# A change to a kernel

A Trainium2 kernel in raw Bass. Each change is traced through the code before it is run; then its result is given, and at the end why.

## The inputs

From the reference program:

~~~python
D_MODEL = 2048
BATCH = 1
SEQ = 256
DEPTH = 1
N_META = 16
CHUNK = 128
Q_BLOCK = 128
RET_HEADS = 8
RET_QK_DIM = 128
RET_V_DIM = 128
MLA_HEADS = 8
MLA_NOPE = 128
MLA_ROPE = 64
MLA_V = 128
MLA_Q_RANK = 512
MLA_KV_RANK = 256
D_MIX = RET_HEADS * RET_V_DIM + MLA_HEADS * MLA_V
IN_SIZES = (RET_HEADS * RET_QK_DIM, RET_HEADS * RET_QK_DIM, RET_HEADS * RET_V_DIM,
            RET_HEADS * RET_V_DIM, MLA_Q_RANK, MLA_KV_RANK, MLA_ROPE)
D_IN = sum(IN_SIZES)
D_FF = 5632
ROPE_THETA = 10000.0
EPS = 1e-6
kernel_name = "hymba_retnet_mla_macaron_sandwich"
_drawn_inputs = setup_inputs
def setup_inputs(seed: int = 0) -> dict:
    key = jax.random.key(seed)
    ks = jax.random.split(key, 24)
    L = DEPTH
    return {
        "x": jax.random.normal(ks[0], (BATCH, SEQ, D_MODEL), jnp.float32),
        "meta_tokens": jax.random.normal(ks[1], (N_META, D_MODEL), jnp.float32),
        "ffn1_pre_norm": _gain(ks[2], (L, D_MODEL)),
        "ffn1_w_gate": _normal(ks[3], (L, D_MODEL, D_FF), D_MODEL),
        "ffn1_w_up": _normal(ks[4], (L, D_MODEL, D_FF), D_MODEL),
        "ffn1_w_down": _normal(ks[5], (L, D_FF, D_MODEL), D_FF),
        "ffn1_post_norm": _gain(ks[6], (L, D_MODEL)),
        "mix_pre_norm": _gain(ks[7], (L, D_MODEL)),
        "w_in": _normal(ks[8], (L, D_MODEL, D_IN), D_MODEL),
        "ret_group_norm": _gain(ks[9], (L, RET_HEADS * RET_V_DIM)),
        "mla_q_norm": _gain(ks[10], (L, MLA_Q_RANK)),
        "mla_w_uq": _normal(ks[11], (L, MLA_Q_RANK, MLA_HEADS * (MLA_NOPE + MLA_ROPE)), MLA_Q_RANK),
        "mla_kv_norm": _gain(ks[12], (L, MLA_KV_RANK)),
        "mla_w_uk": _normal(ks[13], (L, MLA_KV_RANK, MLA_HEADS * MLA_NOPE), MLA_KV_RANK),
        "mla_w_uv": _normal(ks[14], (L, MLA_KV_RANK, MLA_HEADS * MLA_V), MLA_KV_RANK),
        "w_out": _normal(ks[15], (L, D_MIX, D_MODEL), D_MIX),
        "mix_post_norm": _gain(ks[16], (L, D_MODEL)),
        "ffn2_pre_norm": _gain(ks[17], (L, D_MODEL)),
        "ffn2_w_gate": _normal(ks[18], (L, D_MODEL, D_FF), D_MODEL),
        "ffn2_w_up": _normal(ks[19], (L, D_MODEL, D_FF), D_MODEL),
        "ffn2_w_down": _normal(ks[20], (L, D_FF, D_MODEL), D_FF),
        "ffn2_post_norm": _gain(ks[21], (L, D_MODEL)),
    }
def setup_inputs(seed=0):
    import zlib
    import numpy as np
    out = dict(_drawn_inputs(seed))
    spreads = {}
    factors = {'ffn1_pre_norm': 2.695,
     'ffn1_post_norm': 3.858,
     'ret_group_norm': 33.688,
     'mla_q_norm': 8.0,
     'mla_kv_norm': 8.0,
     'mix_post_norm': 11.242,
     'ffn2_pre_norm': 18.984,
     'ffn2_post_norm': 33.92}
    for name, (base, spread) in spreads.items():
        noise = np.random.default_rng([zlib.crc32(name.encode()), seed]).standard_normal(out[name].shape)
        drawn = base * np.exp(spread * noise) if base else spread * noise
        out[name] = __import__('jax').numpy.asarray(drawn.astype(out[name].dtype))
    for name, factor in factors.items():
        out[name] = (out[name] * factor).astype(out[name].dtype)
    return out
~~~

## The kernel

This version passes the check below. Parts that the changes do not touch are left out, as marked.

~~~python
from contextlib import ExitStack
import numpy as np
import concourse.bass as bass
from concourse import mybir
ACT = mybir.ActivationFunctionType
ALU = mybir.AluOpType
AX = mybir.AxisListType
F32 = mybir.dt.float32
F32R = mybir.dt.float32r
P = 128
DM, FF = 2048, 5632
REAL, META = 256, 16
# ... lines 13 to 19 left out
PAIRS = HEADS // 2
# ... lines 21 to 23 left out
SEGS = FF // SEG
FFN_UNITS = 12 * SEGS
PRE_UNITS = 7
PAIR_UNITS = 11
OUT_UNITS = 4
U_FFN = (0, FFN_UNITS + PRE_UNITS + PAIRS * (PAIR_UNITS + OUT_UNITS))
# ... lines 30 to 35 left out
A_MIX = 4 + 4 * SEGS
# ... lines 37 to 44 left out
def pair_unit(p, j):
    if isinstance(p, int):
        return U_MIX + (j if p == 0 else PAIR_UNITS + 15 * (p - 1) + j)
# ... lines 48 to 73 left out
def build(nc, a, out):
    ctx = ExitStack()
    with ctx:
# ... lines 77 to 141 left out
        bank = [ctx.enter_context(nc.psum_tensor(f"bank{i}", [P, 512], F32)) for i in range(8)]
# ... lines 143 to 174 left out
        acc_ready = sem("acc_ready")
# ... lines 176 to 192 left out
        mix_hi_done = sem("mix_hi_done")
# ... lines 194 to 199 left out
        probsT_ready = sem("probsT_ready")
        mla_out = sem("mla_out")
# ... lines 202 to 244 left out
        def _(sp):
            def load(u, u0, halves):
                if not (isinstance(u, int) and u < SLOTS):
# ... lines 248 to 283 left out
            def pair_loads(u, u0, c256, c384, p2):
# ... lines 285 to 296 left out
                if not isinstance(p2, int):
# ... lines 298 to 324 left out
            with sp.Fori(0, PAIRS - 1) as i:
                u0 = U_MIX + PAIR_UNITS
# ... lines 327 to 400 left out
        def _(act_e):
            def copy(o, i):
                return nc.scalar.activation(o, i, ACT.Copy)
            def split(u, u0, kind="full", filled=0):
                act_e.wait_ge(raw_full[u0 % SLOTS], filled + FILL * (u0 // SLOTS + 1))
                if not (isinstance(u, int) and u < SLOTS):
# ... lines 407 to 424 left out
            def square_output(stage, q, n):
                for i in range(4):
                    c = 4 * q + i
                    if q < 3 or i == 3:
                        act_e.wait_ge(acc_ready, A_DONE[stage] + q + 1)
# ... lines 430 to 486 left out
                last = None
                for b in range(P // width):
                    o = b ^ 1
                    last = copy(swap[b * width:(b + 1) * width, 0:n], src[o * width:(o + 1) * width, 0:n])
                last.then_inc(swapped, 1)
            def pair_projections(j, u, r0, h0, first):
                if j in (1, 3, 8, 9):
                    act_e.wait_ge(unit_used, u + j + 1)
                if j == 1:
                    for c in range(2):
                        swap_halves(r0 + c, bank[c], TOK, 64)
                if j == 3:
                    for c in range(2):
                        swap_halves(r0 + 2 + c, bank[2 + c], REAL, 64)
                if j == 7:
                    for c in range(2):
                        act_e.wait_ge(rg_scaled, h0 + c + 1)
                        nc.scalar.activation(ret_gate[:, c, :], ret_gate[:, c, :], ACT.Silu).then_inc(gate_ready, 1)
                if j == 8:
                    for c in range(2):
                        copy(mla_q[:, c, :], bank[c][:, 0:REAL]).then_inc(mq_ready, 1)
                    swap_halves(r0 + 4, bank[2], REAL, 32)
                if j == 9:
                    for c in range(2):
                        copy(mla_k[:, c, :], bank[(3, 0)[c]][:, 0:TOK]).then_inc(mk_ready, 1)
                    for c in range(2):
                        act_e.wait_ge(v_tr, h0 + c + 1)
                        b = bank[(5, 7)[c]]
                        copy(ret_v[:, c, 0:REAL], b[:, 0:REAL])
                        copy(ret_v[0:META, c, REAL:], b[0:META, REAL:3 * P]).then_inc(v_ready, 1)
            def attention(j, h0, m0):
                if j == 1:
                    for c in range(2):
                        act_e.wait_ge(ret_out, h0 + c + 1)
                        copy(ret_o[:, c, :], bank[4 + 2 * c][:, 0:REAL])
                        nc.scalar.activation(ret_sq[:, c, :], bank[4 + 2 * c][:, 0:REAL], ACT.Square).then_inc(ret_sq_done, 1)
                if j == 2:
                    exps(h0)
# ... lines 525 to 541 stand in the diff
                    act_e.wait_ge(neg_max, hd * 2 + (t + 1))
                    nc.scalar.activation(probs[:, t, :], probs[:, t, :], ACT.Exp, bias=small[:, 4 + t:5 + t],
                                         accum_out=small[:, 6 + t:7 + t]).then_inc(exp_done, 1)
            def probs_copy(hd):
                act_e.wait_ge(probs_tr, hd + 1)
                copy(sc[:, 0, 0:3 * P], bank[5][:, 0:3 * P])
                copy(sc[0:META, 0, 3 * P:640], bank[7][0:META, 0:REAL]).then_inc(probsT_ready, 1)
            def mix_hi_ret(h0, m0, c):
                act_e.wait_ge(ret_f, h0 + c + 1)
                copy(dn_hi[:, c, 0:REAL], ret_o[:, c, :]).then_inc(mix_hi_done, 1)
            def mix_hi_mla(hd, c):
                act_e.wait_ge(mla_out, hd + 1)
                copy(dn_hi[:, 2 + c, 0:REAL], bank[4 + 2 * c][:, 0:REAL]).then_inc(mix_hi_done, 1)
            act_e.dma_start(ident[:, :], a["ident"]).then_inc(consts_in, 16)
            for name, at0, rows in (("ffn1_pre_norm", G_PRE[0], KC), ("ffn1_post_norm", G_POST[0], KC),
                                    ("mix_pre_norm", G_PRE[1], KC), ("mix_post_norm", G_POST[1], KC),
                                    ("ffn2_pre_norm", G_PRE[2], KC), ("ffn2_post_norm", G_POST[2], KC),
                                    ("ret_group_norm", G_RET, HEADS), ("mla_q_norm", G_Q, QC),
                                    ("mla_kv_norm", G_KV, CC)):
                act_e.dma_start(gain_rows[at0:at0 + rows, :], a[name].rearrange("o (c p) -> (o c) p", p=P)
                                ).then_inc(consts_in if at0 == 0 else gains_in, 16)
            act_e.dma_start(rope_ret[:, :, :], a["rope_ret"].rearrange("t p n -> p t n")).then_inc(tables_in, 16)
            act_e.dma_start(rope_mla[:, :, :], a["rope_mla"].rearrange("t p n -> p t n")).then_inc(tables_in, 16)
            act_e.dma_start(mask[:, :, :], a["mask"].rearrange("t p n -> p t n")).then_inc(tables_in, 16)
            for c in range(KC):
                if c in UNIT_AT_CHUNK:
                    split(UNIT_AT_CHUNK.index(c), UNIT_AT_CHUNK.index(c))
                if c == 0:
                    act_e.wait_ge(gains_ready, 1)
                operand_hi(0, c, TOK)
            split(3, 3)
            act_e.wait_ge(x_tr, KC)
            act_e.wait_ge(ones_set, 2)
            for c in range(KC):
                square_residual(c, TOK)
            def tail1(u):
                split(u + 2, u + 2, kind="kr" if u + 2 == U_PRE + 2 else "full")
            ffn(0, TOK, tail1)
            std(1, TOK)
            residual_operand(1, TOK)
            def latent_square(before, tiles, n, f):
                for c in range(tiles):
                    act_e.wait_ge(lat_read, before + c + 1)
                    nc.scalar.activation(lat_sq[:, c, 0:n], f[:, c, 0:n], ACT.Square).then_inc(lat_sqd, 1)
            def latent_std(index, rank, n):
                act_e.wait_ge(lat_ms, index + 1)
                nc.scalar.activation(rstd[:, 0:n], bank[7][:, 0:n], ACT.Sqrt, bias=eps, scale=1.0 / rank).then_inc(lat_std, 1)
            def latent_hi(before, tiles, n, f, dst):
                for c in range(tiles):
                    act_e.wait_ge(lat_normed, before + c + 1)
                    copy(dst[:, c, 0:n], f[:, c, 0:n]).then_inc(lat_hi_done, 1)
            for j in range(1, PRE_UNITS):
                u = U_PRE + j
                split(u + 2, u + 2)
                if j == 2:
                    act_e.wait_ge(unit_used, u + 1)
                    swap_halves(0, bank[2], TOK, 32)
                if j == 5:
                    std(2, TOK)
                    latent_square(0, CC, TOK, ckv_f)
            act_e.wait_ge(spilled, 16)
            for j in range(PAIR_UNITS):
                u = U_MIX + j
                split(u + 2, u + 2, kind=pair_kind(j + 2))
                if j == 1:
                    latent_std(0, KV_RANK, TOK)
                    latent_square(CC, QC, REAL, cq_f)
                    latent_hi(0, CC, TOK, ckv_f, ckv_hi)
                if j == 3:
                    latent_std(1, Q_RANK, REAL)
                    latent_hi(CC, QC, REAL, cq_f, cq_hi)
                pair_projections(j, U_MIX, 1, 0, True)
            with act_e.Fori(0, PAIRS - 1) as i:
                u0 = U_MIX + PAIR_UNITS
                u = act_e.snap(i * 15 + u0)
                h0 = act_e.snap(i * 2)
                h1 = act_e.snap(i * 2 + 2)
                r0 = act_e.snap(i * 5 + 6)
                filled = act_e.snap(i * (15 // SLOTS * FILL))
                for j in range(15):
                    split(u + (j + 2), u0 + j + 2, kind=pair_kind(j + 2), filled=filled)
# ... lines 623 to 629 stand in the diff
            residual_operand(2, REAL)
            last = U_ALL - 1
            def tail2(u):
                if u + 2 <= last:
                    split(u + 2, u + 2)
            ffn(1, REAL, tail2)
            std(5, REAL)
            for b in range(4):
                for t in range(2):
                    act_e.wait_ge(out_tr, 2 * b + t + 1)
                    copy(raw[:, t, b * 512:(b + 1) * 512], bank[4 * t + b][:, :]).then_inc(out_ready, 1)
        @block.tensor
        def _(pe):
            mm = nc.tensor.matmul
            def mm3(o, w, wl, x, xl, first, last):
                mm(o, w, x, start=first, stop=False)
                mm(o, w, xl, start=False, stop=False)
                return mm(o, wl, x, start=False, stop=last)
            def first_unit(u, u0, kh, banks, n, fine, after=None):
                pe.wait_ge(lo_ready, u + 1)
                wh, wl = slot(w_hi, u0, k=8), slot(w_lo, u0, k=8)
                last = None
                for k in range(8):
                    kk = 8 * kh + k
                    pe.wait_ge(hn_ready, fine + kk + 1)
                    for c in range(2):
                        cs = slice(c * P, (c + 1) * P)
                        last = mm3(bank[banks[c]][:, 0:n], wh[:, k, cs], wl[:, k, cs],
                                   hn_hi[:, kk, 0:n], hn_lo[:, kk, 0:n], kk == 0, kk == KC - 1)
                    if k == 7:
                        last.then_inc(unit_used, 1)
                    if after is not None:
                        after(kk)
            def proj_unit(u, u0, kh, banks, n):
                pe.wait_ge(lo_ready, u + 1)
                wh, wl = slot(w_hi, u0, k=8), slot(w_lo, u0, k=8)
                last = None
                for c in range(2):
                    for k in range(8):
                        kk = 8 * kh + k
                        cs = slice(c * P, (c + 1) * P)
                        last = mm3(bank[banks[c]][:, 0:n], wh[:, k, cs], wl[:, k, cs],
                                   hn_hi[:, kk, 0:n], hn_lo[:, kk, 0:n], kk == 0, kk == KC - 1)
                last.then_inc(unit_used, 1)
            def down_unit(u, u0, q, n, tiles=False, second=None):
                pe.wait_ge(lo_ready, u + 1)
                wh, wl = slot(w_hi, u0, k=4), slot(w_lo, u0, k=4)
                last = None
                for i, ks in [(i, ks) for ks in ((0, 1), (2, 3)) for i in range(4)] if second else [(i, range(4)) for i in range(4)]:
                    o = bank[(4 if q % 2 == 0 else 0) + i][:, 0:n]
                    if second and i == 0 and ks[0] == 2:
                        pe.wait_ge(*second)
                    for k in ks:
                        cs = slice(i * P, (i + 1) * P)
                        last = mm3(o, wh[:, k, cs], wl[:, k, cs], dn_hi[:, k, 0:n], dn_lo[:, k, 0:n],
                                   k == 0, k == 3)
                    if tiles and i < 3:
                        last.then_inc(tile_done, 1)
                last.then_inc(unit_used, 1)
            def feature_sum(norm, n):
                pe.wait_ge(ssq_ready, norm + 1)
                last = mm(bank[7][:, 0:n], ones[:, :], ssq[:, 0:n], start=True, stop=norm % 2 == 0)
                if norm % 2:
                    for i in range(4):
                        pe.wait_ge(squared, KC * norm + 12 + i + 1)
                        last = mm(bank[7][:, 0:n], ones[:, :], tmp[:, i, 0:n], start=False, stop=i == 3)
                last.then_inc(ms_done, 1)
            def ffn(f, n, after=None):
                U = U_FFN[f]
                ch = 44 * f
                A = A_FFN[f] + 4
                for j in range(8):
                    banks = ((0, 1), (2, 3), (4, 5), (6, 7))[j // 2]
                    if j < 2:
                        first_unit(U + j, U + j, j, banks, n, 2 * KC * f, after if f == 0 else None)
                        continue
                    if j == 2 and f == 0:
                        pe.wait_ge(gains_in, 16 * 8)
                        pe.wait_ge(h_ready, KC)
                        nc.tensor.transpose(bank[7][:, 0:GAINS], gain_rows, ident[0:GAINS, 0:GAINS]).then_inc(gains_tr, 1)
                    if j == 5:
                        if f == 0:
                            pe.wait_ge(gains_ready, 2)
                        feature_sum(4 * f, n)
                    if j == 6:
                        pe.wait_ge(std_done, 4 * f + 1)
                    proj_unit(U + j, U + j, j % 2, banks, n)
                with pe.Fori(0, SEGS - 1) as i:
                    u0 = U + 8
                    u = pe.snap(i * 12 + u0)
                    c0 = pe.snap(i * 4 + (ch + 4))
                    a0 = pe.snap(i * 4 + A)
                    for j in range(4):
                        if j == 0:
                            pe.wait_ge(gate_scaled, c0 - 2)
                            pe.wait_ge(acc_ready, a0)
# ... lines 726 to 728 left out
                    for q in range(4):
# ... lines 730 to 734 left out
                            pe.wait_ge(gate_scaled, c0 + 2)
                            pe.wait_ge(act_done, c0 + 2)
                        if q > 1:
                            pe.wait_ge(acc_ready, a0 + (q - 1))
                        down_unit(u + (4 + q), u0 + 4 + q, q, n,
                                  second=None if q else (act_ready, c0))
                    for j in range(4):
                        if j == 0:
                            pe.wait_ge(acc_ready, a0 + 3)
                        proj_unit(u + (8 + j), u0 + 8 + j, j % 2, ((4, 5), (6, 7))[j // 2], n)
                a0 = A + 4 * (SEGS - 1)
                pe.wait_ge(act_ready, ch + 42)
                pe.wait_ge(gate_scaled, ch + 44)
                pe.wait_ge(act_done, ch + 44)
                for q in range(4):
                    pe.wait_ge(acc_ready, a0 + max(q - 1, 0))
                    u = U + FFN_UNITS - 4 + q
                    down_unit(u, u, q, n, tiles=q == 3, second=None if q else (act_ready, ch + 44))
            def pair_projections(j, u, u0, r0, h0, p0):
                if j < 8:
                    b = ((0, 1), (2, 3))[(j // 2) % 2]
                    n = (TOK, REAL, TOK, REAL)[j // 2]
                    if j == 4:
                        pe.wait_ge(rotated, r0 + 2)
                    if j == 6:
                        pe.wait_ge(rotated, r0 + 4)
                    proj_unit(u + j, u0 + j, j % 2, b, n)
                if j == 8:
                    pe.wait_ge(lo_ready, u + 9)
                    pe.wait_ge(vT_ready, h0 + 2)
                    pe.wait_ge(lat_ready, CC + QC)
                    wh, wl = (slot(r, u0 + 8, k=QC, n=QC * 384) for r in (w_hi, w_lo))
                    last = None
                    for c in range(3):
                        if c == 2:
                            pe.wait_ge(rg_scaled, h0 + 2)
                        for k in range(QC):
                            cs = slice(c * P, (c + 1) * P)
# ... lines 773 to 778 stand in the diff
                            m = META if r == 2 else P
                            last = nc.tensor.transpose(b[0:m, r * P:(r + 1) * P], ret_vT[:, c, r * P:r * P + m], ident[:, :])
                        last.then_inc(v_tr, 1)
                if j == 9:
                    pe.wait_ge(lo_ready, u + 10)
                    wh, wl = (slot(r, u0 + 9, k=CC, n=CC * 256) for r in (w_hi, w_lo))
                    last = None
                    for c in range(2):
                        if c == 1:
                            pe.wait_ge(mq_ready, h0 + 1)
                        for k in range(CC):
                            cs = slice(c * P, (c + 1) * P)
                            last = mm3(bank[(3, 0)[c]][:, 0:TOK], wh[:, k, cs], wl[:, k, cs],
                                       ckv_hi[:, k, 0:TOK], ckv_lo[:, k, 0:TOK], k == 0, k == CC - 1)
                    last.then_inc(unit_used, 1)
                if j == 10:
                    pe.wait_ge(lo_ready, u + 11)
                    wh, wl = (slot(r, u0 + 10, k=CC, n=CC * 256) for r in (w_hi, w_lo))
                    last = None
                    for r in range(3):
                        if r == 0:
                            pe.wait_ge(mq_ready, h0 + 2)
                        if r == 1:
                            pe.wait_ge(rotated, r0 + 5)
                        if r == 2:
                            pe.wait_ge(mk_ready, h0 + 1)
                        o = bank[1 + r][:, 0:REAL]
                        ts = slice(r * P, (r + 1) * P)
                        for k in range(CC):
                            last = mm3(o, ckv_hi[:, k, ts], ckv_lo[:, k, ts], wh[:, k, :], wl[:, k, :],
                                       k == 0, k == CC - 1)
                    last.then_inc(unit_used, 1)
            def values(o, v_real, v_meta, s):
                mm(o[:, 0:REAL], v_real[0], s[:, 0:REAL], start=True, stop=False)
                mm(o[:, P:REAL], v_real[1], s[:, REAL:3 * P], start=False, stop=False)
                return mm(o[:, 0:REAL], v_meta, s[0:META, 3 * P:640], start=False, stop=True)
            def attention(g, h0, r0, p1):
                if g == 0:
                    pe.wait_ge(rotated, r0 + 4)
                    pe.wait_ge(v_ready, h0 + 2)
                    for c in range(2):
                        s, m = bank[4 + 2 * c], bank[5 + 2 * c]
                        k, q = ret_k[:, c, :], ret_q[:, c, :]
                        mm(s[:, 0:REAL], k[:, 0:P], q, start=True, stop=True)
                        mm(s[:, REAL:3 * P], k[:, P:REAL], q[:, P:REAL], start=False, stop=True, skip_group_check=True)
                        mm(m[0:META, 0:REAL], k[:, REAL:TOK], q, start=True, stop=True).then_inc(ret_scores, 1)
                if g == 1:
                    for c in range(2):
                        pe.wait_ge(ret_masked, h0 + c + 1)
                        v = ret_v[:, c, :]
                        values(bank[4 + 2 * c], (v[:, 0:P], v[:, P:REAL]), v[0:META, REAL:3 * P],
                               sc[:, c, :]).then_inc(ret_out, 1)
                if g == 2:
                    for c in range(2):
                        pe.wait_ge(ret_sq_done, h0 + c + 1)
                        mm(bank[4 + 2 * c][:, 0:REAL], ones[:, :], ret_sq[:, c, :], start=True, stop=True).then_inc(ret_ms, 1)
                    mla_s(h0, 0, r0, p1)
                if g == 3:
                    mla_t(h0)
                if g == 4:
                    mla_o(h0, 0)
                    mla_s(h0, 1, r0, p1)
                if g == 5:
                    mla_t(h0 + 1)
                if g == 6:
                    mla_o(h0, 1)
# ... lines 845 to 861 left out
            def mla_o(h0, c):
                pe.wait_ge(probsT_ready, h0 + c + 1)
# ... lines 864 to 876 left out
                for t in range(2):
                    nc.tensor.transpose(b[:, t * P:(t + 1) * P], x_sb[:, t, cs], ident[:, :])
                nc.tensor.transpose(b[:, REAL:TOK], meta_sb[:, cs], ident[0:META, 0:META]).then_inc(x_tr, 1)
            for c in range(X_AHEAD):
                transpose_x(c)
            pe.wait_ge(gains_ready, 1)
            pe.wait_ge(ones_set, 2)
            ffn(0, TOK, after=lambda kk: transpose_x(kk + X_AHEAD) if kk + X_AHEAD < KC else None)
            feature_sum(1, TOK)
            for j in range(2):
                first_unit(U_PRE + j, U_PRE + j, j, (0, 1), TOK, KC)
            u = U_PRE + 2
            pe.wait_ge(lo_ready, u + 1)
            wh, wl = slot(w_hi, u, k=KC), slot(w_lo, u, k=KC)
            for k in range(KC):
                last = mm3(bank[2][:, 0:TOK], wh[:, k, :], wl[:, k, :], hn_hi[:, k, :], hn_lo[:, k, :],
                           k == 0, k == KC - 1)
            last.then_inc(unit_used, 1)
            for j in range(4):
                if j == 2:
                    feature_sum(2, TOK)
                proj_unit(U_PRE + 3 + j, U_PRE + 3 + j, j % 2, ((3, 4), (5, 6))[j // 2], REAL)
            def latent_sum(before, tiles, n):
                for c in range(tiles):
                    pe.wait_ge(lat_sqd, before + c + 1)
                    last = mm(bank[7][:, 0:n], ones[:, :], lat_sq[:, c, 0:n], start=(c == 0), stop=(c == tiles - 1))
                last.then_inc(lat_ms, 1)
            for j in range(PAIR_UNITS):
                if j == 0:
                    pe.wait_ge(lat_read, CC)
                if j == 1:
                    pe.wait_ge(std_done, 3)
                    latent_sum(0, CC, TOK)
                if j == 2:
                    pe.wait_ge(rotated, 1)
                    pe.wait_ge(lat_read, CC + 2)
                if j == 3:
# ... lines 914 to 920 stand in the diff
                h0 = pe.snap(i * 2)
                h1 = pe.snap(i * 2 + 2)
                r0 = pe.snap(i * 5 + 1)
# ... lines 924 to 933 stand in the diff
                    if j in STAGE:
                        attention(STAGE[j], h0, r0, p1)
                for q in range(4):
                    if q == 0:
                        pe.wait_ge(mix_ready, h0 * 2 + 2)
                        pe.wait_ge(v_ready, h1 + 2)
                    if q == 1:
                        pe.wait_ge(mk_ready, h1 + 2)
                        pe.wait_ge(mv_ready, p1 + 1)
                    if q > 1:
                        pe.wait_ge(acc_ready, a0 + (q - 1))
                    down_unit(u + (11 + q), u0 + 11 + q, q, REAL,
                              second=None if q else (mix_ready, h0 * 2 + 4))
            a0 = A_MIX + 4 + 4 * (PAIRS - 1)
            pe.wait_ge(acc_ready, a0)
            pe.wait_ge(mv_ready, PAIRS)
            for g in range(7):
                attention(g, HEADS - 2, 1 + 5 * (PAIRS - 1), PAIRS)
            pe.wait_ge(mix_ready, 4 * PAIRS)
            for q in range(4):
                if q > 1:
                    pe.wait_ge(acc_ready, a0 + q - 1)
                u = U_FFN[1] - 4 + q
                down_unit(u, u, q, REAL, tiles=q == 3)
            feature_sum(3, REAL)
            ffn(1, REAL)
            feature_sum(5, REAL)
            pe.wait_ge(rstd_done, 6)
            for b in range(4):
                for i in range(4):
                    c = 4 * b + i
                    pe.wait_ge(h_ready, 3 * KC + c + 1)
                    for t in range(2):
                        tr = nc.tensor.transpose(bank[4 * t + b][:, i * P:(i + 1) * P], h[:, c, t * P:(t + 1) * P], ident[:, :])
                        if i == 3:
                            tr.then_inc(out_tr, 1)
        @block.vector
        def _(dve):
# ... lines 972 to 985 left out
            def add_group(u, q, ready, n):
                dve.wait_ge(unit_used, u + 1)
                dve.wait_ge(acc_ready, ready)
# ... lines 989 to 993 left out
                last.then_inc(acc_ready, 1)
            def last_units(stage, u, tail):
# ... lines 996 to 1000 left out
                dve.wait_ge(acc_ready, A_DONE[stage])
                for i in range(4):
# ... lines 1003 to 1007 left out
                    tt(t, t, bank[i][:, 0:n], ALU.add).then_inc(tile_added if i < 3 else acc_ready, 1)
# ... lines 1009 to 1029 left out
            def pre_norm(norm, n):
                invert(norm, r_pre, n)
                for q in range(4):
                    nc.vector.memset(acc_t[:, 4 * q:4 * q + 4, :], 0.0).then_inc(acc_ready, 1)
            def ffn(f, n, tail):
                U = U_FFN[f]
                ch = 44 * f
                A = A_FFN[f] + 4
                def gate_scale(u, c0, first_bank):
                    dve.wait_ge(unit_used, u + 1)
                    for c in range(2):
                        if not (isinstance(c0, int) and c0 + c < 2):
                            dve.wait_ge(act_done, c0 + c - 1)
                        tt(sil[:, c, 0:n], bank[first_bank + c][:, 0:n], r_pre[:, 0:n], ALU.mult).then_inc(gate_scaled, 1)
                def up_times(u, c0, first_bank):
                    dve.wait_ge(unit_used, u + 1)
                    for c in range(2):
                        if not (isinstance(c0, int) and c0 + c < 2):
# ... lines 1048 to 1070 left out
                with dve.Fori(0, SEGS - 1) as i:
# ... lines 1072 to 1074 left out
                    a0 = dve.snap(i * 4 + A)
                    for j in range(12):
# ... lines 1077 to 1081 left out
                        if 4 <= j < 8:
                            add_group(u + j, j - 4, a0 + (j - 4 - 3), n)
# ... lines 1084 to 1094 left out
                own.step(tt(swap[:, 0:n], swap[:, 0:n], table[:, 1, 0:n], ALU.mult))
                own.wait()
                last = tt(dst, prod[:, 0:n], swap[:, 0:n], ALU.add)
                if factor is not None:
                    own.step(last)
                    own.wait()
                    last = tt(dst, dst, factor[:, 0:n], ALU.mult)
                last.then_inc(rotated, 1)
                dve.wait_ge(rotated, index + 1)
            def pair_projections(j, u, r0, h0, p0):
                if j == 1:
                    for c in range(2):
                        rotate(r0 + c, bank[c], TOK, rope_ret, ret_k[:, c, :])
                if j == 3:
                    for c in range(2):
                        rotate(r0 + 2 + c, bank[2 + c], REAL, rope_ret, ret_q[:, c, :])
                if j == 5:
                    dve.wait_ge(unit_used, u + 6)
                    for c in range(2):
                        tt(ret_vT[:, c, :], bank[c][:, 0:TOK], r_pre[:, :], ALU.mult).then_inc(vT_ready, 1)
                if j == 7:
                    dve.wait_ge(unit_used, u + 8)
                    for c in range(2):
                        tt(ret_gate[:, c, :], bank[2 + c][:, 0:REAL], r_pre[:, 0:REAL], ALU.mult).then_inc(rg_scaled, 1)
                if j == 8:
                    rotate(r0 + 4, bank[2], REAL, rope_mla, mla_qr)
                if j == 10:
                    dve.wait_ge(unit_used, u + 11)
                    nc.vector.tensor_copy(mla_v[:, 0, :], bank[1][:, 0:REAL])
                    nc.vector.tensor_copy(mla_v[:, 1, :], bank[2][:, 0:REAL])
                    nc.vector.tensor_copy(mla_v[0:META, 2, :], bank[3][0:META, 0:REAL]).then_inc(mv_ready, 1)
            def attention(j, h0, p0):
                if j == 0:
                    dve.wait_ge(decay_in, p0 * 32 + 32)
                    for c in range(2):
                        dve.wait_ge(ret_scores, h0 + c + 1)
                        tt(sc[:, c, 0:3 * P], bank[4 + 2 * c][:, 0:3 * P], decay[:, c, :], ALU.mult)
                        tt(sc[0:META, c, 3 * P:640], bank[5 + 2 * c][0:META, 0:REAL], decay_meta[0:META, c, :], ALU.mult).then_inc(ret_masked, 1)
# ... lines 1133 to 1146 stand in the diff
                    b = bank[(5, 7)[t]][:, 0:TOK]
                    dve.wait_ge(mla_scores, hd * 2 + (t + 1))
                    own.step(stt(out=probs[:, t, :], in0=b, scalar=MLA_SCALE, in1=mask[:, t, :], op0=ALU.mult, op1=ALU.add))
                    own.wait()
                    own.step(nc.vector.reduce_max(small[:, 2 + t:3 + t], probs[:, t, :], AX.X))
                    own.wait()
                    ts(small[:, 4 + t:5 + t], small[:, 2 + t:3 + t], -1.0, None, ALU.mult).then_inc(neg_max, 1)
                for t in range(2):
                    dve.wait_ge(exp_done, hd * 2 + (t + 1))
                    own.step(nc.vector.reciprocal(small[:, 10 + t:11 + t], small[:, 6 + t:7 + t]))
                    own.wait()
                    ts(probs[:, t, :], probs[:, t, :], small[:, 10 + t:11 + t], None, ALU.mult).then_inc(probs_ready, 1)
            def group_norm(h0, p0, c):
                dve.wait_ge(ret_std, h0 + c + 1)
                dve.wait_ge(gate_ready, h0 + c + 1)
                own.step(nc.vector.reciprocal(ret_rs[:, c, :], ret_rs[:, c, :]))
                own.wait()
                own.step(tt(ret_o[:, c, :], ret_o[:, c, :], ret_rs[:, c, :], ALU.mult))
                own.wait()
                stt(out=ret_o[:, c, :], in0=ret_o[:, c, :], scalar=small[:, 8 + c:9 + c], in1=ret_gate[:, c, :],
                    op0=ALU.mult, op1=ALU.mult).then_inc(ret_f, 1)
                dve.wait_ge(mix_hi_done, p0 * 4 + (c + 1))
                tt(dn_lo[:, c, 0:REAL], ret_o[:, c, :], dn_hi[:, c, 0:REAL].bitcast(F32), ALU.subtract).then_inc(mix_ready, 1)
            def mla_lo(h0, p0, c):
                dve.wait_ge(mix_hi_done, p0 * 4 + (c + 3))
                tt(dn_lo[:, 2 + c, 0:REAL], bank[4 + 2 * c][:, 0:REAL], dn_hi[:, 2 + c, 0:REAL].bitcast(F32), ALU.subtract).then_inc(mix_ready, 1)
            split(0, 0)
            dve.wait_ge(gains_tr, 1)
            nc.vector.tensor_copy(gains[:, 0:KC], bank[0][:, 0:KC]).then_inc(gains_ready, 1)
            dve.wait_ge(gains_ready, 1)
            for c in range(KC + 2):
                if c in UNIT_AT_CHUNK[1:]:
                    split(UNIT_AT_CHUNK.index(c), UNIT_AT_CHUNK.index(c))
                if c < KC:
                    dve.wait_ge(x_tr, c + 1)
                    nc.vector.tensor_copy(h[:, c, :], bank[2 + c % X_AHEAD][:, 0:TOK]).then_inc(h_ready, 1)
                if c >= 2:
                    operand_lo(0, c - 2, TOK)
# ... lines 1185 to 1202 left out
                own.step(nc.vector.reciprocal(rstd[:, 0:n], rstd[:, 0:n]))
                own.wait()
                for c in range(tiles):
                    stt(out=f[:, c, 0:n], in0=f[:, c, 0:n], scalar=gains[:, gain + c:gain + c + 1],
                        in1=rstd[:, 0:n], op0=ALU.mult, op1=ALU.mult).then_inc(lat_normed, 1)
                for c in range(tiles):
                    dve.wait_ge(lat_hi_done, before + c + 1)
                    tt(lo[:, c, 0:n], f[:, c, 0:n], hi[:, c, 0:n].bitcast(F32), ALU.subtract).then_inc(lat_ready, 1)
            for j in range(1, PRE_UNITS):
                u = U_PRE + j
                split(u + 2, u + 2)
                if j == 5:
                    pre_norm(2, TOK)
                    latent_read(U_PRE + 1, 0, CC, TOK, (0, 1), ckv_f)
                    rotate(0, bank[2], TOK, rope_mla, mla_kr, r_pre)
                    latent_read(U_PRE + 4, 0, 2, REAL, (3, 4), cq_f)
                    for t in range(2):
                        own.step(tt(rope_ret[:, t, :], rope_ret[:, t, :], r_pre[:, :], ALU.mult))
                if j == 6:
                    latent_read(U_PRE + 6, 2, 2, REAL, (5, 6), cq_f)
            own.wait()
            dve.wait_ge(spilled, 16)
            for j in range(PAIR_UNITS):
                u = U_MIX + j
                split(u + 2, u + 2, kind=pair_kind(j + 2))
                if j == 1:
                    latent_norm(0, 0, CC, TOK, ckv_f, G_KV, ckv_hi, ckv_lo)
                if j == 3:
                    latent_norm(1, CC, QC, REAL, cq_f, G_Q, cq_hi, cq_lo)
                pair_projections(j, U_MIX, 1, 0, 0)
            with dve.Fori(0, PAIRS - 1) as i:
                u0 = U_MIX + PAIR_UNITS
                u = dve.snap(i * 15 + u0)
                h0 = dve.snap(i * 2)
                h1 = dve.snap(i * 2 + 2)
                r0 = dve.snap(i * 5 + 6)
                a0 = dve.snap(i * 4 + (A_MIX + 4))
                PER = 27
                own.turn, own.per, start = i, PER, own.n
                for j in range(15):
                    split(u + (j + 2), u0 + j + 2, kind=pair_kind(j + 2))
                    attention(j, h0, i)
                    if j < PAIR_UNITS:
                        pair_projections(j, u, r0, h1, i + 1)
                    else:
# ... lines 1248 to 1254 stand in the diff
            def tail(u):
                if u + 2 < U_ALL:
                    split(u + 2, u + 2)
            ffn(1, REAL, tail)
            post_norm(2, REAL)
_INS = ["x", "meta_tokens", "ffn1_pre_norm", "ffn1_w_gate", "ffn1_w_up", "ffn1_w_down",
        "ffn1_post_norm", "mix_pre_norm", "w_in", "ret_group_norm", "mla_q_norm", "mla_w_uq",
        "mla_kv_norm", "mla_w_uk", "mla_w_uv", "w_out", "mix_post_norm", "ffn2_pre_norm",
        "ffn2_w_gate", "ffn2_w_up", "ffn2_w_down", "ffn2_post_norm"]
def kernel(**inputs):
    import concourse.bacc as bacc
    from concourse.bass_utils import run_bass_kernel_spmd
    nc = bacc.Bacc("TRN2", target_bir_lowering=False, num_devices=1)
    arrays, aps = {}, {}
    for name in _INS:
        x = np.ascontiguousarray(inputs[name])
        if x.ndim == 3:
            x = x.reshape(x.shape[1:])
        arrays[f"in_{name}"] = x
    for name, x in constants().items():
        arrays[f"in_{name}"] = x
    for name, x in arrays.items():
        aps[name[3:]] = nc.dram_tensor(name, x.shape, mybir.dt.from_np(x.dtype), kind="ExternalInput").ap()
    out = nc.dram_tensor("out_dram", (REAL, DM), F32, kind="ExternalOutput").ap()
    build(nc, aps, out)
    r = run_bass_kernel_spmd(nc, [arrays], core_ids=[0])
    return r.results[0]["out_dram"].reshape(1, REAL, DM)
~~~

## The check

Each version is built for the chip and then run in the instruction-level simulator with its race detector on. The run must end, and the outputs must be finite and agree with the reference within bounds. A version can fail by a data race, a semaphore race, a deadlock, NaN or inf, wrong values, a read of memory that it has not written, or a refusal by the build. The simulator fills memory that was never written with NaN and refuses most reads of bytes that still belong to an earlier tile.

## Change 1, to the kernel above

~~~diff
--- before.py
+++ after.py
@@ -525,17 +525,17 @@
                     for c in range(2):
                         act_e.wait_ge(ret_ms, h0 + c + 1)
                         nc.scalar.activation(ret_rs[:, c, :], bank[4 + 2 * c][:, 0:REAL], ACT.Sqrt, bias=eps, scale=1.0 / DH).then_inc(ret_std, 1)
-                if j == 3:
-                    mix_hi_ret(h0, m0, 0)
                 if j == 4:
                     probs_copy(h0)
+                    mix_hi_ret(h0, m0, 0)
+                if j == 5:
+                    exps(h0 + 1)
+                if j == 6:
                     mix_hi_ret(h0, m0, 1)
-                if j == 5:
                     mix_hi_mla(h0, 0)
-                    exps(h0 + 1)
                 if j == 7:
                     probs_copy(h0 + 1)
-                if j == 8:
+                if j == 10:
                     mix_hi_mla(h0 + 1, 1)
             def exps(hd):
                 for t in range(2):
@@ -623,7 +623,7 @@
                     attention(j, h0, 0)
                     if j < PAIR_UNITS:
                         pair_projections(j, u, r0, h1, False)
-            for j in range(1, 9):
+            for j in range(1, PAIR_UNITS):
                 attention(j, HEADS - 2, 0)
             last_units(1, U_FFN[1] - 4, lambda u: split(u + 2, u + 2))
             std(3, REAL)
@@ -773,6 +773,8 @@
                             last = mm3(bank[c][:, 0:REAL], wh[:, k, cs], wl[:, k, cs], cq_hi[:, k, :], cq_lo[:, k, :],
                                        k == 0, k == QC - 1)
                     last.then_inc(unit_used, 1)
+                    if not isinstance(h0, int):
+                        pe.wait_ge(probsT_ready, h0)
                     for c in range(2):
                         b = bank[(5, 7)[c]]
                         for r in range(3):
@@ -914,7 +916,7 @@
                     pe.wait_ge(lat_std, 1)
                     latent_sum(CC, QC, REAL)
                 pair_projections(j, U_MIX, U_MIX, 1, 0, 0)
-            STAGE = {0: 1, 1: 2, 3: 3, 4: 4, 6: 5, 7: 6}
+            STAGE = {0: 1, 1: 2, 3: 3, 4: 4, 6: 5, 9: 6}
             with pe.Fori(0, PAIRS - 1) as i:
                 u0 = U_MIX + PAIR_UNITS
                 u = pe.snap(i * 15 + u0)
@@ -924,10 +926,11 @@
                 r1 = pe.snap(i * 5 + 6)
                 p1 = pe.snap(i + 1)
                 a0 = pe.snap(i * 4 + (A_MIX + 4))
-                pe.wait_ge(acc_ready, a0)
+                pe.wait_ge(acc_ready, a0 - 1)
                 attention(0, h0, r0, p1)
                 for j in range(PAIR_UNITS):
                     if j == 0:
+                        pe.wait_ge(acc_ready, a0)
                         pe.wait_ge(mk_ready, h0 + 2)
                         pe.wait_ge(mv_ready, p1)
                     pair_projections(j, u, u0, r1, h1, p1)
@@ -1133,14 +1136,14 @@
                     own.step(nc.vector.tensor_copy(small[:, 8:10], gains[:, bass.ds(h0 + G_RET, 2)]))
                 if j == 2:
                     softmax(h0)
-                if j == 3:
+                if j == 4:
                     group_norm(h0, p0, 0)
-                if j == 4:
+                if j == 5:
+                    softmax(h0 + 1)
+                if j == 6:
                     group_norm(h0, p0, 1)
-                if j == 5:
                     mla_lo(h0, p0, 0)
-                    softmax(h0 + 1)
-                if j == 8:
+                if j == 10:
                     mla_lo(h0, p0, 1)
             def softmax(hd):
                 for t in range(2):
@@ -1248,7 +1251,7 @@
                         add_group(u + j, j - 11, a0 + (j - 11 - 3), REAL)
                 assert own.n - start == PER, own.n - start
                 own.n, own.turn = start + PER * (PAIRS - 1), None
-            for j in range(9):
+            for j in range(PAIR_UNITS):
                 attention(j, HEADS - 2, PAIRS - 1)
             last_units(1, U_FFN[1] - 4, lambda u: split(u + 2, u + 2))
             post_norm(1, REAL)
~~~

### Trace

1. The hunks in diff order.
 - ACT `attention`: `mix_hi_ret(.,0)` goes from j 3 to 4, `mix_hi_ret(.,1)` from 4 to 6, `mix_hi_mla(h0, 0)` from 5 to 6, `mix_hi_mla(h0 + 1, 1)` from 8 to 10. Touches `dn_hi`, banks 4 and 6, `mix_hi_done`.
 - ACT epilogue range becomes 1..10.
 - PE j 8: a new wait on `probsT_ready` before the `ret_vT` transposes into banks 5 and 7.
 - PE `STAGE`: stage 6 goes from j 7 to j 9; `mla_o(h0, 1)`, bank 6.
 - PE loop head: `acc_ready` wait `a0 - 1` before stage 0, `a0` at j 0.
 - DVE `attention`: group norms to j 4 and 6, `softmax(h0 + 1)` stays at 5, `mla_lo(.,0)` to 6, `mla_lo(.,1)` to 10. Touches `dn_lo`, `mix_ready`.
 - DVE epilogue range becomes 0..10.

2. Counts of the moved increments. For i=0, `mix_hi_done` rises to 1 (ACT j 4), 2 and 3 (j 6), 4 (j 10). DVE waits for `p0*4 + 1`, `+2`, `+3`, `+4` in that same order. `mix_ready` rises 1, 2, 3, 4 at DVE j 4, 6, 6, 10. For i=1 each is 4 higher, and for the last trip 4·(PAIRS-2) higher. The epilogues run j up to 10, so the last pair also receives its fourth increment, and PE's `pe.wait_ge(mix_ready, 4 * PAIRS)` is met. Values agree.

3. `own` steps: do the moved calls upset `PER = 27`? Each call occurs once per trip as before, so the number of `own.step` calls is unchanged. Closed.

4. The new `pe.wait_ge(probsT_ready, h0)`: inside the function h0 is the caller's h1, 2i+2. `probs_copy(h0 + 1)` waits `probs_tr` 2i+2 and makes `probsT_ready` 2i+2. At i=0 the wait is 2, i.e. heads 0 and 1 copied out of banks 5 and 7. That protects the transposes into those banks, since stage 6 no longer supplies the wait at j 7. In the prologue h0 is the int 0 and no wait is emitted; no probabilities exist yet.

5. Can that wait deadlock? PE j 6 issues stage 5, after DVE j 5's `softmax(h0 + 1)`, which needs ACT j 5 `exps` and PE j 4's scores. ACT j 7's `probs_copy` follows ACT j 6, which needs `ret_f` from DVE j 6 and `mla_out` from PE j 4. DVE j 6 needs only ACT j 6 in turn, alternately: ret_f, `mix_hi_done` 2, `mix_hi_done` 3. PE's `unit_used` for unit 8 is attached before the new wait. No cycle is seen in printed lines.

6. `acc_ready` at `a0 - 1`: stage 0 writes banks 4 to 7. The preceding down units use 4..7 for q 0 and 2, 0..3 for q 1 and 3. The group add for q=2 brings `acc_ready` to a0-1, thus banks 4..7 are drained. The projection at j 0 writes banks 0 and 1 and follows the full `a0` wait. At i=0 the increments in question are the memsets of `pre_norm`, and `v_ready` 2 covers the prologue copies out of banks 5 and 7. This closes.

7. `sc[:, 0]` under the later `mla_o(h0, 1)`: filled by ACT j 7, read by PE j 9. The next writer is the next trip's masking on DVE, behind `ret_scores`, which PE raises in program order after j 9. Closed.

8. Bank 4: `mla_o(h0, 0)` at PE j 4 writes it; ACT j 6 and DVE j 6 read it. The next writer is the down unit q 0, i=0. PE j 10 has waited for `rotated` r0+5, raised by DVE j 8's `rotate` after `mla_lo(.,0)` in DVE order. The DVE read itself waited on `mix_hi_done`, so ACT's read is before it too. Ordered.

9. Bank 6: `mla_o(h0, 1)` at PE j 9; readers are `copy(dn_hi[:, 2 + c, 0:REAL], bank[4 + 2 * c]...)` with c=1 at ACT j 10, and `tt(dn_lo[:, 2 + c, 0:REAL], bank[4 + 2 * c]...)` at DVE j 10. Next writer: `down_unit(u + 11, ...)`, q=0. Its order is `for ks in ((0, 1), (2, 3)) for i in range(4)`, with output `bank[4 + i]`. The `second` wait, `mix_ready` h0*2+4, stands only at `i == 0 and ks[0] == 2`. The first pass, i=0..3 with ks (0,1), therefore writes banks 4, 5, 6, 7 before it. Which waits order that write of bank 6 after the readers?

10. PE's waits after stage 6, with i=0:
 - j 10: `lo_ready` u+11, the split at DVE j 8; `mq_ready` (ACT j 8); `rotated` r0+5 (DVE j 8); `mk_ready` (ACT j 9).
 - q 0: `mix_ready` 2, from DVE j 6; `v_ready` h1+2 = 4, from ACT j 9.
 - `down_unit`: `lo_ready` u+12 for unit u+11, split at DVE j 9 by `split(u + (j + 2), ...)`.
 All come from ACT up to j 9 and DVE up to j 9. Both readers stand at j 10. `mv_ready`, raised in DVE j 10 after `mla_lo`, is awaited only at q 1.

11. In the old order the readers stood at j 8: ACT's copy preceded `v_ready` and `mk_ready`, and DVE's `mla_lo` preceded the `rotate` that PE awaited. The move to j 10 loses these orderings. PE can thus issue the k=0 matmul, `start=True`, into bank 6 while ACT or DVE still has to read the attention output. The Trainium skill's PSUM page says two engines on the same bank and quadrant at once collide and need a semaphore guard. Followed to a failure: every loop trip, starting at i=0.

12. Could the matmuls hide it? Bank 6 is the third group of the first pass, and PE program order alone does not order ACT or DVE. Left-out lines 845 to 876 contain the stage helpers, which run before the j 10 work and cannot order a reader that itself follows `mla_out`. The ACT reader waits for `mla_out`, and nothing printed answers back before the write.

13. Epilogue: PE waits for `mix_ready` 4*PAIRS before its down units, so the last pair is safe. The fault is confined to the loop.

14. Weighing: counts, the new `probsT_ready` wait and the earlier stage 0 hold. The unguarded write of bank 6 against the reads at j 10 exists on every schedule as a missing order, and would be reported before any comparison of values. Overwritten attention output could also give wrong values, but later. The forecast is a data race on PSUM bank 6.

Verdict before the run: it fails with a data race (chance of passing: 5 in 100).

### Result

The version failed with a data race.

~~~text
PsumBankConflict: PSUM bank conflict (core 0): PE WRITE(bank6) and the earlier Activation READ(bank6) both use PSUM bank 6, partitions 0-31, and nothing orders them: the earlier instruction is Activation instruction #430 and engine PE is only synchronized with Activation instructions through #428.
Prior Instruction I-1681 : ACT Activation wait:S[mla_out]>=R[Activation_tmp_1536] out=[dt.float32r@dn_hi_set+816:[[1088, 128], [1, 256]]] in=[dt.float32@bank6_set:[[512, 128], [1, 256]], 0, 1, 0] func=ActivationFunctionType.Copy  update:S[mix_hi_done]++1
Current Instruction I-4877 :  PE Matmult out=[dt.float32@bank6_set:[[512, 128], [1, 256]]] in=[dt.float32r@dn_hi_set:[[1088, 128], [1, 256]], dt.float32r@w_hi_set+4352:[[6144, 128], [1, 128]]] start_tensor_calc=True stop_tensor_calc=False tile_size=(128, 128) tile_position=(0, 0) 
~~~

## Trying a fix

Steps 9 to 11 found this. PE instruction I-4877 is the first-pass matmul of `down_unit` q 0 into bank 6; Activation I-1681, instruction #430, is `mix_hi_mla(h0 + 1, 1)`, and PE is synchronized only through #428. Waiting at q 0 for `mix_ready` `h0 * 2 + 4` covers both readers.

~~~diff
--- before.py
+++ after.py
@@ -939,5 +939,5 @@
                 for q in range(4):
                     if q == 0:
-                        pe.wait_ge(mix_ready, h0 * 2 + 2)
+                        pe.wait_ge(mix_ready, h0 * 2 + 4)
                         pe.wait_ge(v_ready, h1 + 2)
                     if q == 1:
~~~

The fourth increment of a trip comes from DVE's read of bank 6, which itself waited for ACT's read through `mix_hi_done`, so both precede the matmul. No cycle appears: the readers need `mla_out` from PE j 9 and nothing of the down units. The later `second` wait becomes redundant but harmless. The remaining risk is another missing order hidden behind this one, likely in left-out lines; the printed buffers and banks look ordered. Chance of passing: 86 in 100.

The patched version passed the check.

The pass confirms that the `mix_ready` wait closes the missing order and adds no deadlock in the simulator; the patched version was not run on a chip. It cures the fault but adds more order than needed. Banks 4 and 5 also wait in the first pass, so its overlap with `mla_lo(h0, p0, 1)` is given up. A wait inside `down_unit`, just before the first pass reaches `i == 2`, would keep part of it.

## Why change 1 failed

The deciding rule is in the message and in the Trainium skill's PSUM page: two engines on one bank and quadrant need a semaphore between them. Before the change, the reads at j 8 preceded ACT's `v_ready` and DVE's `rotate`, both of which PE awaited. A chip could be harmed, depending on timing: a collision there corrupts reads, and a matmul that came before the reads would overwrite the attention output.

The trace in hindsight. The forecast of the trace was right. Steps 9 and 10 decided it, and they hold; step 11 correctly named the protection lost with j 8. The first result settles the missing order between ACT's read and PE's write; the DVE read of the same bank is unordered by the same code, but the message does not name it. Step 5 rests partly on left-out helpers for its no-cycle finding. The patched version keeps the new `probsT_ready` wait and the `a0 - 1` wait and ends its run, which supports steps 4 to 6 in the simulator.

To carry over. When the readers of a PSUM bank move later in a software pipeline, list the waits that the writer's engine has passed by the time of its next write, and check that each moved reader comes before the increments that one of them counts. In a matmul unit split into passes, check the first pass bank by bank, since a wait that stands only at the second pass guards no write of the first.
